# A change to a kernel

A Trainium2 kernel in raw Bass. Each change is traced through the code before it is run; then its result is given, and at the end why.

## The inputs

From the reference program:

~~~python
D_MODEL = 2048
BATCH = 1
SEQ = 256
DEPTH = 1
DEC_BATCH = 8
DEC_SEQ = 1
PAST_LEN = 1024
PAGE_SIZE = 128
N_ATTN_HEADS = 16
HEAD_DIM = 64
ATTN_WIDTH = N_ATTN_HEADS * HEAD_DIM
MOBA_BLOCK = 256
MOBA_TOPK = 3
Q_SWEEP = 16
D_INNER = D_MODEL
SSM_HEADDIM = 64
N_SSM_HEADS = D_INNER // SSM_HEADDIM
N_SSM_GROUPS = 8
D_STATE = 128
CONV_WIDTH = 4
CONV_DIM = D_INNER + 2 * N_SSM_GROUPS * D_STATE
SSD_CHUNK = 128
D_FF = -(-8 * D_MODEL // (3 * 256)) * 256
EPS = 1e-6
IN_PROJ_DIM = 3 * ATTN_WIDTH + D_INNER + CONV_DIM + N_SSM_HEADS + 2 * D_MODEL
kernel_name = "moba_mamba2_gated_parallel_decoder_step"
_drawn_inputs = setup_inputs
def setup_inputs(seed: int = 0) -> dict:
    key = jax.random.key(seed)
    ks = jax.random.split(key, 28)
    f32 = jnp.float32
    n_pages = PAST_LEN // PAGE_SIZE
    n_used = DEC_BATCH * n_pages
    n_phys = n_used + (n_used + 3) // 4
    def nrm(k, shape, scale=1.0):
        return scale * jax.random.normal(k, shape, f32)
    def gain(k, n):
        return 1.0 + 0.05 * jax.random.normal(k, (DEPTH, n), f32)
    page_table = jax.random.permutation(ks[6], n_phys)[:n_used].reshape(DEC_BATCH, n_pages).astype(jnp.int32)
    dt0 = jnp.exp(jax.random.uniform(ks[11], (DEPTH, N_SSM_HEADS), f32, math.log(1e-3), math.log(1e-1)))
    dt_bias = dt0 + jnp.log(-jnp.expm1(-dt0))
    a_log = jnp.log(jax.random.uniform(ks[12], (DEPTH, N_SSM_HEADS), f32, 1.0, 16.0))
    return {
        "x_prompt": nrm(ks[0], (BATCH, SEQ, D_MODEL)),
        "x_sample": nrm(ks[1], (DEC_BATCH, DEC_SEQ, D_MODEL)),
        "cache_k": nrm(ks[2], (DEPTH, n_phys, PAGE_SIZE, N_ATTN_HEADS, HEAD_DIM)),
        "cache_v": nrm(ks[3], (DEPTH, n_phys, PAGE_SIZE, N_ATTN_HEADS, HEAD_DIM)),
        "state_conv": nrm(ks[4], (DEPTH, DEC_BATCH, CONV_WIDTH - 1, CONV_DIM)),
        "state_ssm": nrm(ks[5], (DEPTH, DEC_BATCH, N_SSM_HEADS, SSM_HEADDIM, D_STATE), 0.3),
        "page_table": page_table,
        "norm_mix_pre": gain(ks[7], D_MODEL),
        "w_in": nrm(ks[8], (DEPTH, D_MODEL, IN_PROJ_DIM), D_MODEL ** -0.5),
        "conv_w": nrm(ks[9], (DEPTH, CONV_WIDTH, CONV_DIM), CONV_WIDTH ** -0.5),
        "conv_b": nrm(ks[10], (DEPTH, CONV_DIM), 0.01),
        "dt_bias": dt_bias,
        "a_log": a_log,
        "d_skip": 1.0 + 0.05 * jax.random.normal(ks[13], (DEPTH, N_SSM_HEADS), f32),
        "ssm_norm": gain(ks[14], D_INNER),
        "w_attn_out": nrm(ks[15], (DEPTH, ATTN_WIDTH, D_MODEL), ATTN_WIDTH ** -0.5),
        "w_ssm_out": nrm(ks[16], (DEPTH, D_INNER, D_MODEL), D_INNER ** -0.5),
        "w_out": nrm(ks[17], (DEPTH, D_MODEL, D_MODEL), D_MODEL ** -0.5),
        "norm_mix_post": gain(ks[18], D_MODEL),
        "norm_ffn_pre": gain(ks[19], D_MODEL),
        "w_gate": nrm(ks[20], (DEPTH, D_MODEL, D_FF), D_MODEL ** -0.5),
        "w_up": nrm(ks[21], (DEPTH, D_MODEL, D_FF), D_MODEL ** -0.5),
        "w_down": nrm(ks[22], (DEPTH, D_FF, D_MODEL), D_FF ** -0.5),
        "norm_ffn_post": gain(ks[23], D_MODEL),
    }
def setup_inputs(seed=0):
    import zlib
    import numpy as np
    out = dict(_drawn_inputs(seed))
    spreads = {}
    factors = {'conv_b': 3.569}
    for name, (base, spread) in spreads.items():
        noise = np.random.default_rng([zlib.crc32(name.encode()), seed]).standard_normal(out[name].shape)
        drawn = base * np.exp(spread * noise) if base else spread * noise
        out[name] = __import__('jax').numpy.asarray(drawn.astype(out[name].dtype))
    for name, factor in factors.items():
        out[name] = (out[name] * factor).astype(out[name].dtype)
    return out
~~~

## The kernel

This version passes the check below. Parts that the changes do not touch are left out, as marked.

~~~python
import concourse.bass as bass
from concourse import mybir
from contextlib import ExitStack
fp32 = mybir.dt.float32
f32r = mybir.dt.float32r
i32 = mybir.dt.int32
ALU = mybir.AluOpType
ACT = mybir.ActivationFunctionType
AX = mybir.AxisListType
P = 128
D = 2048
KT = D // P
TP = 256
NB = 8
T = TP + NB
HEADS = 16
HD = 64
AW = HEADS * HD
AT = AW // P
# ... lines 20 to 26 left out
PAST = 1024
PG = 128
NPG = PAST // PG
# ... lines 30 to 40 left out
def bass_hybrid_decoder_layer(nc, a, o):
    ctx = ExitStack()
    with ctx:
        def sem(name):
            return ctx.enter_context(nc.semaphore(name))
        base = (nc.sbuf_base + 63) // 64 * 64
# ... lines 47 to 58 left out
        ones = keep("ones", [P, P])
# ... lines 60 to 62 left out
        hmask = keep("hmask", [P, 8])
# ... lines 64 to 90 left out
        attn = at("attn", [P, AT, T], fp32, A0)
# ... lines 92 to 112 left out
        sc_flat = at("sc_flat", [P, (NPG + 1) * P + HEADS], fp32, S0)
        sc = sc_flat[:, 0:(NPG + 1) * P].rearrange("p (g b h) -> p g b h", b=NB, h=HEADS)
# ... lines 115 to 138 left out
        own_t = at("own_t", [P, NB * AT], fp32, J1 + 5376)
# ... lines 140 to 192 left out
        part = att_st[:, :, :].rearrange("p a b -> p (a b)")
# ... lines 194 to 198 left out
        side = [ctx.enter_context(nc.psum_tensor(f"side{n}", [P, 512], fp32)) for n in range(4)]
# ... lines 200 to 291 left out
        VE = [[155, 160, 166, 171], [177, 182, 187, 192], [198, 204, 209, 214], [220, 225, 229, 233]]
# ... lines 293 to 295 left out
        K_AT = [30 + int(K_PACE * m) for m in range(NB * NPG)]
        V_AT = [x for four in VE for x in four]
        names = (
# ... lines 299 to 303 left out
            "bc_turned bc_out bp_done bd_cp s2_dec s2_sum st_sum st_mul z_tanh u_done qb_in k_mul k_red sm_pe max_dve "
            "p_sub p_exp p_sum p_done v_mm vm_done vs_mm v_cp smp_cp own_done us_done un_sq un_add un_mm un_sd un_mul u_hi u_lo "
            "a_hi_done a_lo_done ao_sum ao_hi ao_lo sq_done tk_acc tk_sum tk_tr ts_dve ts_pe ts_act tk_turned tk_put tk_back tk_sd m_x1 x1_back x1_out x1_in r2_sd "
            "r2_diag r2_mm ff_tanh ff_prod ff_hi ff_lo yo_done y_out dve_self act_self gp_self").split()
        (hi_done, lo_done, mm_done, rows_in, vecs_in, state_in, cs_out, consts_made, cst_t, rows_cp,
# ... lines 309 to 313 left out
         u_done, qb_in, k_mul, k_red, sm_pe, max_dve, p_sub, p_exp, p_sum, p_done, v_mm, vm_done,
         vs_mm, v_cp, smp_cp, own_done, us_done, un_sq, un_add, un_mm, un_sd, un_mul, u_hi, u_lo, a_hi_done, a_lo_done, ao_sum, ao_hi, ao_lo, sq_done, tk_acc, tk_sum,
         tk_tr, ts_dve, ts_pe, ts_act, tk_turned, tk_put, tk_back, tk_sd, m_x1, x1_back, x1_out, x1_in, r2_sd, r2_diag, r2_mm, ff_tanh, ff_prod, ff_hi,
         ff_lo, yo_done, y_out, dve_self, act_self, gp_self) = [sem(n) for n in names]
        free_out = [sem(f"free_out{n}") for n in range(2)]
        gs_out = [sem(f"gs_out{n}") for n in range(2)]
        ct_out = sem("ct_out")
        loaded = [sem(f"loaded{s}") for s in range(LOADS)]
        x_in = [sem(f"x_in{c}") for c in range(3)]
        kv_in = [sem(f"kv_in{s}") for s in range(4)]
        st_in = [sem(f"st_in{s}") for s in range(3)]
        s2_in = [sem(f"s2_in{s}") for s in range(2)]
        s2_out = [sem(f"s2_out{s}") for s in range(2)]
        MASKS = 16
        def rounded(b):
            return w_ff[:, b - EARLY[0]] if b in EARLY else w_hi[:, b % RING]
        def wait(eng, s, v):
            if v > 0:
                eng.wait_ge(s, v)
        def then(eng, ins, s, v):
            ins.then_inc(s, 1)
            eng.wait_ge(s, v)
        def all_freed(eng, kind, i):
            p = at_pair[kind, i]
# ... lines 338 to 349 left out
        def by_head(x):
            return x.rearrange("p (h d) -> p h d", d=HD)
# ... lines 352 to 370 left out
        def value_slot(m, half, e):
            i = (4 * m + 2 * half + e) % 6
            return kv[:, i, :] if i < 4 else more_v[:, i - 4, :]
# ... lines 374 to 389 left out
        def _(sp):
# ... lines 391 to 416 left out
            def page_of(b, g):
                return sp.value_load(pages[0:1, NPG * b + g:NPG * b + g + 1], min_val=0,
                                     max_val=a["cache_k"].shape[1] - 1)
            def conv_state(b):
                if b == 2:
                    sp.wait_ge(gp_self, MASKS + 1)
# ... lines 423 to 426 left out
            def key_loads(b):
                for m in range(NB * NPG):
                    if b != max(K_AT[m] - 6, ROWS[0] + 5):
                        continue
                    n, g = m // NPG, m % NPG
# ... lines 432 to 435 left out
                    if g == 0:
                        wait(sp, k_mul, NPG * (n - 1) + 1)
                        sp.dma_start(qb[:, n % 2, :], q_row[n, :].partition_broadcast(P)).then_inc(qb_in, 16)
                    src = kc[bass.ds(page_of(n, g), 1)].rearrange("g p n -> p (g n)")
                    wait(sp, k_red, m - 3)
                    sp.dma_start(page_slot(m), src).then_inc(kv_in[m % 4], 16)
            def value_loads(b):
                for m in range(16):
                    w, k = m // 4, m % 4
                    for half in range(2):
                        if b != V_AT[m] - (6, 4)[half]:
                            continue
                        if m == 0 and half == 0:
                            sp.wait_ge(k_red, NB * NPG)
                        if m == 1 and half == 0:
# ... lines 451 to 457 stand in the diff
            hs = a["state_ssm"][0].rearrange("b h p n -> b (h p) n")
            ho = o["ssm_sample"][0].rearrange("b h p n -> b (h p) n")
            def state_rows(x, n, r):
                return x[n, r * 512:(r + 1) * 512, :].rearrange("(t p) n -> p t n", p=P)
            def states(b):
                for m in range(4 * NB):
                    r, n = m // NB, m % NB
# ... lines 465 to 514 left out
            def decay_rows(b):
# ... lines 516 to 519 left out
                if b == DT + 23:
                    sp.wait_ge(rows_put, 32)
                    by_half = ex_row.rearrange("(t e) n -> e t n", e=2)
                    for e in range(2):
                        sp.dma_start(scal[e * HD:(e + 1) * HD, :, :], by_half[e].partition_broadcast(HD))\
                            .then_inc(sc_in, 16)
                for g in range(NG):
                    if b == SSD[g]:
                        if g == 0:
                            sp.wait_ge(pv_mm, AT)
# ... lines 530 to 589 left out
            for n in range(LOADS):
                if n == 0:
# ... lines 592 to 594 left out
                    continue
# ... lines 596 to 602 left out
            for n, (j, c) in enumerate(y_order):
                if n == len(y_order) - 2:
                    continue
                cols = slice(j * 512, (j + 1) * 512)
# ... lines 607 to 620 left out
        def _(gp):
# ... lines 622 to 625 left out
            def drained(ins):
                made[1] += 1
                then(gp, ins, gp_self, made[1])
            made_one(gp.memset(ident[:, :], 0.0))
            made_one(gp.affine_select(out=ident[:, :], in_=ident[:, :], compare_op=ALU.not_equal, fill=1.0, base=0,
                                      pattern=[[-1, P]], channel_multiplier=1))
            made_one(gp.memset(eps[:, :], EPS))
            made_one(gp.memset(ones[:, :], 1.0))
# ... lines 634 to 638 left out
            drained(gp.affine_select(out=upper[:, :], in_=ones[:, :], compare_op=ALU.is_ge, fill=0.0, base=0,
                                     pattern=[[1, P]], channel_multiplier=-1))
            drained(gp.memset(cmask[:, :], 0.0))
            drained(gp.affine_select(out=cmask[:, P:TP], in_=cmask[:, P:TP], compare_op=ALU.is_ge, fill=NEGF, base=0,
                                     pattern=[[-1, P]], channel_multiplier=1))
            drained(gp.memset(dmask[:, :], 0.0))
            drained(gp.affine_select(out=dmask[:, :], in_=dmask[:, :], compare_op=ALU.is_equal, fill=NEG, base=0,
                                     pattern=[[-1, 64]], channel_multiplier=1))
            drained(gp.memset(bsel[:, :], 1.0))
            for sign, off in ((1, 0), (-1, 31)):
                drained(gp.affine_select(out=bsel[:, :], in_=bsel[:, :], compare_op=ALU.is_ge, fill=0.0, base=off,
# ... lines 650 to 658 stand in the diff
            gp.wait_ge(vecs_in, 64)
            for h in range(2):
                rows = slice(h * HD, (h + 1) * HD)
                drained(gp.tensor_copy(dskip[rows, :], dsk[rows, h:SH:2]))
            gp.wait_ge(cst_turned, 1)
            gp.wait_ge(rows_cp, 3)
            olds = state_t[:, :, 0:3 * NB].rearrange("p t (b w) -> p t b w", w=3)
            for w in range(3):
                k = conv_k[:, w, :].unsqueeze(2).to_broadcast([P, CT, NB])
                drained(gp.tensor_tensor(out=sp_w[:, w], in0=olds[:, :, :, w], in1=k, op=ALU.mult))
            drained(gp.tensor_tensor(out=sp_w[:, 0], in0=sp_w[:, 0], in1=sp_w[:, 1], op=ALU.add))
            drained(gp.tensor_tensor(out=sp_w[:, 0], in0=sp_w[:, 0], in1=sp_w[:, 2], op=ALU.add))
            bias = conv_bias[:, :].unsqueeze(2).to_broadcast([P, CT, NB])
            then(gp, gp.tensor_tensor(out=spre[:, :, :], in0=sp_w[:, 0], in1=bias, op=ALU.add), spre_done, 1)
            def keys(b):
                for m in range(NB * NPG):
                    if b != K_AT[m]:
                        continue
                    n = m // NPG
                    if m % NPG == 0:
                        gp.wait_ge(qb_in, 16 * (n + 1))
                    gp.wait_ge(kv_in[m % 4], 16 * (m // 4 + 1))
                    for c in range(4):
                        cols = slice(c * 256, (c + 1) * 256)
# ... lines 683 to 688 stand in the diff
                    if d == 5:
                        gp.wait_ge(dt_act, 8)
                        gp.wait_ge(xdt_done, 2 * g + 1)
                        wait(gp, fin_mm, g)
                        wait(gp, y_mm, g)
                        w = dend[:, 0, 4 * g:4 * g + 4].unsqueeze(2).to_broadcast([P, 4, HD])
                        then(gp, gp.tensor_tensor(out=by_head(xw1[:, 0]), in0=by_head(xdt[:, 0]), in1=w, op=ALU.mult),
                             xw_done, 3 * g + 1)
                        w = cdec[:, 4 * g:4 * g + 4].unsqueeze(2).to_broadcast([P, 4, HD])
                        gp.tensor_tensor(out=by_head(xw[:, :]), in0=by_head(xw1[:, 0]), in1=w, op=ALU.mult)\
                            .then_inc(xw_done, 1)
                    if d == 6:
                        gp.wait_ge(xdt_done, 2 * g + 2)
                        w = dend[:, 1, 4 * g:4 * g + 4].unsqueeze(2).to_broadcast([P, 4, HD])
                        gp.tensor_tensor(out=by_head(xw1[:, 1]), in0=by_head(xdt[:, 1]), in1=w, op=ALU.mult)\
                            .then_inc(xw_done, 1)
# ... lines 705 to 710 stand in the diff
                return nc.scalar.activation(out, in_, f, **kw)
            self_count = [0]
            def drained(ins):
                self_count[0] += 1
                then(act, ins, act_self, self_count[0])
            def first_rounding(b):
# ... lines 717 to 720 left out
                elif blk.n == 0 or b == 1:
                    act.wait_ge(loaded[s], 16 * (blk.load // LOADS + 1))
                if b == EARLY[0]:
                    act.wait_ge(a_lo_done, AT)
# ... lines 725 to 815 left out
            def attention(b):
                for i in range(AT):
# ... lines 818 to 837 left out
                    if d == 14:
                        act.wait_ge(pv_mm, i + 1)
                        for n in range(2):
                            func(attn[:, i, n * P:(n + 1) * P], side[2 + n][:, 3 * P:4 * P]).then_inc(attn_cp, 1)
# ... lines 842 to 848 left out
            def ssd(b):
                for g in range(NG):
# ... lines 851 to 860 left out
                    if d in (7, 8):
                        c, own = d - 7, (dec_a[:, :, 0:P], dec_b[:, :, :])[d - 7]
# ... lines 863 to 869 left out
                        func(own, own, ACT.Exp, scale=-1.0).then_inc(e_done, 1)
# ... lines 871 to 892 left out
            def softmax(b):
                if b == SEL + 16:
                    act.wait_ge(p_sub, 1)
                    func(sc[:, :, :, :], sc[:, :, :, :], ACT.Exp, scale=SCALE).then_inc(p_exp, 1)
# ... lines 897 to 916 left out
            def attn_halves(b):
                if b == B_AO - 2:
                    act.wait_ge(v_cp, 4)
                    act.wait_ge(u_lo, KT)
                    for k in range(AT):
                        func(a_hi[:, k, :], attn[:, k, :]).then_inc(a_hi_done, 1)
# ... lines 923 to 931 left out
            def x1_squares(j):
# ... lines 933 to 936 left out
                if j == 0:
                    func(mtok[:, 2, 0:P], x1s, ACT.Square, accum_out=part[:, 8:9]).then_inc(ts_act, 1)
# ... lines 939 to 950 left out
            def evac(pr, i, p):
                par = p % 2
                for n in range(pr.halves):
# ... lines 954 to 965 left out
                    elif pr.kind == "ga":
                        act.wait_ge(k_mul, NB * NPG)
# ... lines 968 to 981 left out
                    elif pr.kind in ("o", "dn"):
                        base = 0 if pr.kind == "o" else KT
                        if i == 7:
                            act.wait_ge(tk_tr, base // 4 + n + 1)
                        if i == 0 and base:
                            act.wait_ge(tk_tr, 4)
                        wait(act, tk_acc, base // KT * 7 + i)
                        if i == 0:
                            wait(act, tk_sum, base // KT)
# ... lines 991 to 1042 left out
        def _(dve):
            v = nc.vector
            self_count = [0]
            def drained(ins):
                self_count[0] += 1
                then(dve, ins, dve_self, self_count[0])
# ... lines 1049 to 1072 left out
            def x_first_lo(k):
                dve.wait_ge(h_hi, k + 1)
                stt(x_lo[:, k, 0:TP], h_bank[0][k % 6][:, 0:TP], gains[:, 0, k:k + 1],
                    x_hi[:, k, 0:TP].bitcast(fp32), ALU.mult, ALU.subtract).then_inc(h_lo, 1)
            def h_lo_of(k, gain, m):
                dve.wait_ge(h_hi, KT * m + k + 1)
                stt(x_lo[:, k, 0:TP], h_bank[m][k % len(h_bank[m])][:, 0:TP], gains[:, gain, k:k + 1],
                    x_hi[:, k, 0:TP].bitcast(fp32), ALU.mult, ALU.subtract).then_inc(h_lo, 1)
# ... lines 1081 to 1091 left out
            for c in range(2):
                dve.wait_ge(x_in[c], 16)
                half = xtok[:, c, 1024:2048]
                drained(stt(junk2[:, c, :], half, 1.0, half, ALU.mult, ALU.mult, accum_out=nsum[:, 1, c:c + 1]))
# ... lines 1096 to 1102 left out
            for n in range(2):
                half = xtok[:, 1, n * 1024:(n + 1) * 1024]
                v.tensor_scalar(half, half, nrs[:, 0, 1:2], None, ALU.mult).then_inc(x_half1, 1)
# ... lines 1106 to 1138 left out
            def token_rows(b):
                for m in range(1, 5):
                    if b == ROWS[m]:
                        half = (m - 1) % 2
                        all_freed(dve, "kv"[m // 3], 2 * half + 1)
                        src, dst, ts = (kT, vT)[m // 3], (k_blocks, v_blocks)[m // 3], slice(4 * half, 4 * half + 4)
                        v.transpose(dst[:, ts, :], src[:, ts, 0:TP]).then_inc(kv_turned, 1)
            def own_scores(b):
                if b == ROWS[2] + 6:
                    dve.wait_ge(row_cp, 2)
                    dve.wait_ge(gp_self, MASKS)
                    own = sc_flat[:, NPG * P:(NPG + 1) * P].rearrange("p (q e) -> p q e", e=2)
                    drained(mul(qk[:, :], srow[:, 0, :], srow[:, 1, :]))
                    drained(v.tensor_reduce(out=own_s[:, :], in_=qk[:, :].rearrange("p (e d) -> p e d", d=HD),
                                            axis=AX.X, op=ALU.add))
                    drained(v.tensor_copy(own, dmask[:, :].unsqueeze(2).to_broadcast([P, 64, 2])))
                    v.tensor_tensor(own[0:64], own[0:64], own_s[:, :].unsqueeze(1).to_broadcast([64, 64, 2]), ALU.add)\
                        .then_inc(own_put, 1)
            def attention(b):
                for i in range(AT):
                    d = b - ATT - 5 * i
                    if d == 4:
                        dve.wait_ge(k_out, KV_OUT)
                        dve.wait_ge(gp_self, MASKS)
# ... lines 1163 to 1226 left out
            def ssd(b):
                for g in range(NG):
                    d = b - SSD[g]
                    if d in (4, 5):
# ... lines 1231 to 1234 left out
                        w = dtok[:, 0, c, 4 * g:4 * g + 4].unsqueeze(2).to_broadcast([P, 4, HD])
                        mul(by_head(xdt[:, c]), by_head(side[2 - c][:, 0:256]), w).then_inc(xdt_done, 1)
                    if d == 10:
                        dve.wait_ge(cb_mm, g + 1)
                        drained(mul(cbm[:, :].rearrange("p (c i) -> p c i", c=2),
                                    side[2][:, :].rearrange("p (c i) -> p c i", c=2)[:, :, 0:P],
                                    upper[:, :].unsqueeze(1).to_broadcast([P, 2, P])))
                        dve.wait_ge(e_done, 2 * g + 2)
                        own, past, late = dec_a[:, :, 0:P], dec_a[:, :, P:TP], dec_b[:, :, :]
                        mul(past, past, side[2][:, P:2 * P].unsqueeze(1).to_broadcast([P, 4, P]))
                        mul(own, own, cbm[:, 0:P].unsqueeze(1).to_broadcast([P, 4, P]))
                        mul(late, late, cbm[:, P:2 * P].unsqueeze(1).to_broadcast([P, 4, P])).then_inc(m_done, 1)
                    if d == Y_AT[g] - SSD[g] + 4:
                        dve.wait_ge(y_mm, g + 1)
                        for t in range(2):
                            x = u[:, 2 * g + t, 0:TP]
                            ins = stt(x, x, dskip[:, 2 * g + t:2 * g + t + 1], side[0][:, t * 256:(t + 1) * 256],
                                      ALU.mult, ALU.add)
                        ins.then_inc(y_done, 1)
            def keys(b):
                for m in range(NB * NPG):
                    if b == K_AT[m] + 2:
                        n, g = m // NPG, m % NPG
                        dve.wait_ge(k_mul, m + 1)
                        v.tensor_reduce(out=sc[:, g, n, :], in_=by_head(page_slot(m)), axis=AX.X, op=ALU.add)\
                            .then_inc(k_red, 1)
            def softmax(b):
                scp = sc[:, :, :, :].rearrange("p g b h -> p g (b h)")
                low, eq, rest = m_w[:, 4, :], m_w[:, 5, :], m_w[:, 6, :]
                every = [P, NPG + 1, P]
# ... lines 1265 to 1270 left out
                if b == SEL + 8:
# ... lines 1272 to 1275 left out
                    drained(v.tensor_scalar(rest, m_w[:, 3, :], -1.0, 1.0, ALU.mult, ALU.add))
# ... lines 1277 to 1280 left out
                if b == SEL + 9:
                    for n in range(NBLK):
                        drop = (rest if n == 0 else m_w[:, n, :]).unsqueeze(1).to_broadcast([P, 2, P])
                        drained(stt(scp[:, 2 * n:2 * n + 2], drop, NEG, scp[:, 2 * n:2 * n + 2], ALU.mult, ALU.add))
                    v.tensor_reduce(out=m_w[:, 5, :], in_=scp.rearrange("p g x -> p x g"), axis=AX.X, op=ALU.max)\
                        .then_inc(max_dve, 1)
                if b == SEL + 12:
                    dve.wait_ge(sm_pe, 3)
                    then(dve, v.tensor_reduce(out=m_w[:, 6, 0:1], in_=side[3][:, 0:P], axis=AX.X, op=ALU.max), max_dve, 4)
                    v.tensor_scalar(m_w[:, 7, :], ident[:, :], m_w[:, 6, 0:1], None, ALU.mult).then_inc(max_dve, 1)
                if b == SEL + 15:
                    dve.wait_ge(sm_pe, 4)
                    v.tensor_tensor(scp, scp, side[3][:, 0:P].unsqueeze(1).to_broadcast(every), ALU.subtract)\
# ... lines 1294 to 1298 left out
                if b == SEL + 20:
                    dve.wait_ge(sm_pe, 5)
                    drained(v.reciprocal(m_w[:, 9, :], side[3][:, 0:P]))
                    drained(mul(scp, scp, m_w[:, 9, :].unsqueeze(1).to_broadcast(every)))
                    own = sc_flat[0:64, NPG * P:(NPG + 1) * P].rearrange("p (q e) -> p e q", e=2)
                    v.tensor_reduce(out=own_p[:, :], in_=own, axis=AX.X, op=ALU.add).then_inc(p_done, 1)
                if b == SEL + 23:
                    dve.wait_ge(sm_pe, 6)
                    dve.wait_ge(smp_cp, 3)
# ... lines 1308 to 1326 stand in the diff
                    if b == STATE[m] + 1:
                        r, n, s = m // NB, m % NB, m % 3
                        dve.wait_ge(st_in[s], 32 * (m // 3 + 1))
                        wait(dve, st_sum, m)
                        c = crows[:, s].unsqueeze(2).to_broadcast([P, 2, 2, P])
                        mul(stx[:, :, :].rearrange("p (g t) n -> p g t n", g=2),
                            st[:, s].rearrange("p (g t) n -> p g t n", g=2), c).then_inc(st_mul, 1)
            def new_states(b):
                for m in range(4 * NB):
                    if b == FS[m] + 1:
                        r, n, s = m // NB, m % NB, m % 2
                        dve.wait_ge(s2_dec, m + 1)
                        for t in range(4):
                            ins = stt(st2[:, s, t, :], brows[:, s, t // 2, :], xdts[:, 4 * r + t, n:n + 1], st2[:, s, t, :],
                                      ALU.mult, ALU.add)
# ... lines 1342 to 1346 left out
            def sample_u(b):
                for r in range(4):
                    if b == max(STATE[NB * r + 7] + 3, evac_at(at_pair["z", 2 * r + 1]) + 1):
                        dve.wait_ge(st_sum, NB * (r + 1))
                        dve.wait_ge(u_done, 4 * r + 4)
                        ts = slice(4 * r, 4 * r + 4)
                        xn = u[:, ts, TP:T]
                        dve.wait_ge(bd_cp, r + 1)
                        ys = ysam[:, ts, :]
                        both = both_t[:, :].rearrange("p (t b) -> p t b", b=NB)
                        by_pair = "p (g t) b -> p g t b"
                        drained(mul(xn, xn, dskip[:, ts].unsqueeze(2).to_broadcast([P, 4, NB])))
                        drained(mul(ys, ys, scal[:, ts, NB:2 * NB]))
                        drained(mul(both.rearrange(by_pair, g=2), xdts[:, ts, :].rearrange(by_pair, g=2),
                                    bcd[:, r].unsqueeze(2).to_broadcast([P, 2, 2, NB])))
                        drained(v.tensor_tensor(ys, ys, both, ALU.add))
                        drained(v.tensor_tensor(xn, xn, ys, ALU.add))
                        drained(mul(xn, xn, zs[:, ts, :]))
                        v.tensor_scalar(xn, xn, 0.5, None, ALU.mult).then_inc(us_done, 1)
# ... lines 1366 to 1369 left out
            def u_norm(b):
# ... lines 1371 to 1373 left out
                for g in range(NG):
# ... lines 1375 to 1378 left out
                    if b == UN[g] + 5:
                        dve.wait_ge(un_sd, g + 1)
                        drained(v.reciprocal(un[:, g % 4, :], un[:, g % 4, :]))
                        for t in (2 * g, 2 * g + 1):
                            stt(u[:, t, :], u[:, t, :], gains[:, 4, t:t + 1], un[:, g % 4, :], ALU.mult, ALU.mult)\
# ... lines 1384 to 1387 left out
            def attn_halves(b):
                if b == B_AO - 2:
                    for k in range(AT):
                        dve.wait_ge(a_hi_done, k + 1)
                        v.tensor_tensor(a_lo[:, k, :], attn[:, k, :], a_hi[:, k, :].bitcast(fp32), ALU.subtract)\
                            .then_inc(a_lo_done, 1)
            def x1_chunk(j, c0=0, c1=512):
                cols = slice(j * 512 + c0, j * 512 + c1)
# ... lines 1396 to 1399 left out
                for c in range(2):
                    m = mtok[:, c, cols] if j < 3 else side[c][:, :]
                    x = x1tok[:, c, cols]
                    stt(x, m, nrs[:, 1, c:c + 1], x, ALU.mult, ALU.add).then_inc(m_x1, 1)
            def sample_columns(i):
                return v.tensor_copy(tmps[:, :, 2 * i:2 * i + 2], tmp[:, :, TP:T].rearrange("p n b -> p b n"))
            def second_norm():
# ... lines 1407 to 1411 left out
                stt(x1s, side[2][:, 0:P], nrs[:, 1, 2:3], x1s, ALU.mult, ALU.add).then_inc(ts_dve, 1)
                x1_chunk(0, P, 512)
                dve.wait_ge(ts_pe, 3)
                mul(hs, side[2][:, 256:384].rearrange("p (b t) -> p t b", t=KT),
                    gains[:, 2, :].unsqueeze(2).to_broadcast([P, KT, NB])).then_inc(ts_dve, 1)
# ... lines 1417 to 1442 left out
            def evac(pr, i, p):
# ... lines 1444 to 1446 left out
                if pr.kind == "z":
                    for n in range(2):
# ... lines 1449 to 1455 left out
                        stt(x, tmp[:, n, 0:TP], 0.5, x, ALU.mult, ALU.mult).then_inc(u_done, 1)
# ... lines 1457 to 1475 left out
                if pr.kind in ("o", "dn") and i < 7:
                    done = (7 if pr.kind == "dn" else 0) + i
                    dve.wait_ge(free_out[par], freed(p))
                    if done == 0:
                        v.tensor_copy(spread.rearrange("p (b t) -> p b t", t=KT),
                                      ident[0:NB, 0:NB].unsqueeze(2).to_broadcast([NB, NB, KT])).then_inc(ts_dve, 1)
# ... lines 1482 to 1553 left out
            for j, c in y_order:
# ... lines 1555 to 1560 left out
                stt(y, f_part(j, c), nrs[:, 3, c:c + 1], y, ALU.mult, ALU.add).then_inc(yo_done, 1)
        @block.tensor
        def _(pe):
            mm = nc.tensor.matmul
# ... lines 1565 to 1569 left out
            def products(b, blk):
# ... lines 1571 to 1585 left out
                if pr.kind == "ao" and fresh:
                    pe.wait_ge(a_lo_done, AT)
# ... lines 1588 to 1607 left out
            def fresh_products(b, blk):
# ... lines 1609 to 1613 left out
                for k in range(KG):
# ... lines 1615 to 1618 left out
                    if x == 10:
                        pe.wait_ge(ts_act, 4)
                        mm(side[2][:, 130:132], same[:, :], part[:, 8:10], start=True, stop=True).then_inc(ts_pe, 1)
# ... lines 1622 to 1670 left out
            def time_steps(b):
# ... lines 1672 to 1677 left out
                if b == DT + 6:
                    pe.wait_ge(dt_dve, 4)
                    pe.wait_ge(gp_self, MASKS)
# ... lines 1681 to 1688 left out
            def attention(b):
                for i in range(AT):
                    d = b - ATT - 5 * i
                    if d == 0:
# ... lines 1693 to 1695 left out
                        heads = [[y[x * HD:(x + 1) * HD, i, :] for y in (attn, kT)] for x in range(2)]
# ... lines 1697 to 1709 left out
                    if d == 10:
                        pe.wait_ge(v_back, 32)
                        pe.wait_ge(pt_cp, 2 * i + 2)
                        heads = [(slice(x * HD, (x + 1) * HD), slice(i * P + x * HD, i * P + (x + 1) * HD))
# ... lines 1714 to 1720 left out
            def ssd(b):
                for g in range(NG):
                    d = b - SSD[g]
                    j = g // 2
                    if b == Y_AT[g]:
                        wait(pe, y_done, g)
                        pe.wait_ge(m_done, g + 1)
                        for t in range(2):
                            heads = [(h, slice(h % 2 * HD, (h % 2 + 1) * HD)) for h in (2 * t, 2 * t + 1)]
                            early, late = slice(t * TP, t * TP + P), slice(t * TP + P, (t + 1) * TP)
                            for h, rows in heads:
                                mm(side[0][rows, early], xdt[:, 0, h * HD:(h + 1) * HD], dec_a[:, h, 0:P],
                                   start=True, stop=True)
                            for h, rows in heads:
                                mm(side[0][rows, late], xw1[:, 0, h * HD:(h + 1) * HD], dec_a[:, h, P:TP],
                                   start=True, stop=False)
                            for h, rows in heads:
                                ins = mm(side[0][rows, late], xdt[:, 1, h * HD:(h + 1) * HD], dec_b[:, h, :],
                                         start=False, stop=True)
                        ins.then_inc(y_mm, 1)
                for g in range(NG):
                    d = b - SSD[g]
                    j = g // 2
                    if d == 0:
                        pe.wait_ge(attn_cp, 2 * AT)
# ... lines 1746 to 1750 left out
                        for c in range(2):
                            cols = slice(c * P, (c + 1) * P)
                            for t in range(2):
                                turn(side[2 - c][:, t * P:(t + 1) * P], u[:, 2 * g + t, cols])
                            if c == 0 and g % 2 == 0:
                                pe.wait_ge(bp_done, j + 1)
                                mm(side[2][:, 384:384 + 2 * NB], ones[:, :], bcp[:, :, :].rearrange("p t b -> p (t b)"),
                                   start=True, stop=True)
                            turn(side[2 - c][:, 256:384], bc_tile(0, g)[:, cols]).then_inc(tr_mm, 1)
                    if d == 6:
                        pe.wait_ge(xdt_done, 2 * g + 2)
                        pe.wait_ge(bt_cp, 2 * g + 2)
                        mm(side[2][:, 0:TP], bc_tile(0, g)[:, 0:P], bc_tile(1, g)[:, 0:TP], start=True, stop=True)
                        mm(side[2][:, TP:TP + P], bc_tile(0, g)[:, P:TP], bc_tile(1, g)[:, P:TP], start=True, stop=True)\
                            .then_inc(cb_mm, 1)
                        pe.wait_ge(xw_done, 3 * g + 3)
                        for t in range(2):
                            out, cols = side[1][:, t * P:(t + 1) * P], slice(t * P, (t + 1) * P)
                            mm(out, xw[:, cols], btok[:, 0, :], start=True, stop=False)
                            ins = mm(out, xw1[:, 1, cols], btok[:, 1, :], start=False, stop=True)
                        ins.then_inc(fin_mm, 1)
            def softmax(b):
                if b in (SEL, SEL + 3):
                    n = (b - SEL) // 3
                    pe.wait_ge(attn_cp, 2 * AT)
                    if n == 0:
                        pe.wait_ge(k_red, NB * NPG)
                        pe.wait_ge(own_put, 1)
                    wait(pe, max_dve, n)
                    mm(side[3][:, :], ones[:, :], sc[:, 4 * n:4 * n + 4].rearrange("p g b h -> p (g b h)"),
# ... lines 1781 to 1784 left out
                if b == SEL + 19:
                    pe.wait_ge(p_done, 1)
                    for e in range(2):
                        ins = mm(side[3][e * HD:(e + 1) * HD, 0:64], own_p[:, e:e + 1].to_broadcast([64, HD]),
                                 ident[0:64, 0:64], start=True, stop=True)
                    ins.then_inc(sm_pe, 1)
                if b == SEL + 11:
                    pe.wait_ge(max_dve, 5)
                    mm(side[3][:, 0:P], ones[:, :], m_w[:, 7, :], start=True, stop=True).then_inc(sm_pe, 1)
                if b == SEL + 16:
                    pe.wait_ge(p_sum, 1)
                    mm(side[3][:, 0:P], ones[:, :], m_w[:, 8, :], start=True, stop=True).then_inc(sm_pe, 1)
            def values(b):
                for m in range(16):
                    if b != V_AT[m]:
                        continue
                    w, k = m // 4, m % 4
                    if k == 0:
                        pe.wait_ge(own_done, 1)
                        wait(pe, v_cp, w)
                    for half in range(2):
# ... lines 1806 to 1818 stand in the diff
                        for k in range(4):
                            ins = mm(side[3][:, 4 * k:4 * k + 4], heads[:, k * P:(k + 1) * P], bsel[:, :],
                                     start=True, stop=True)
                        ins.then_inc(vs_mm, 1)
            def u_norm(b):
                for g in range(NG):
                    if b == UN[g]:
# ... lines 1826 to 1829 left out
                        mm(u_psum(g), ones[:, :], u_sq[:, 2 * (g % 2), :], start=True, stop=True).then_inc(un_mm, 1)
            def token_sums(pr, i, p):
                if pr.kind not in ("o", "dn"):
                    return
                base, par = 0 if pr.kind == "o" else KT, p % 2
                if i == 1 and base == 0:
                    pe.wait_ge(un_sd, NG)
                    pe.wait_ge(v_cp, 4)
                if i == 7:
                    pe.wait_ge(tk_acc, 14 if base else 7)
                    for n, part in enumerate((acc[:, :], sq[:, 0, :], sq[:, 1, :])):
                        if n:
                            pe.wait_ge(sq_done, base + KT - 2 + n)
                        for c in range(2):
                            ins = mm(side[3][:, 2 * c:2 * c + 2], part[:, c * P:(c + 1) * P], ones[:, 0:2],
                                     start=(n == 0 and c == 0), stop=(n == 2), skip_group_check=True)
                    ins.then_inc(tk_sum, 1)
                if i >= 6:
                    pe.wait_ge(free_out[par], freed(p))
                    for n in range(2):
                        t = 2 * i + n
                        cols = slice(t % 4 * P, t % 4 * P + P)
# ... lines 1852 to 1854 left out
                if pr.kind == "o" and i == 1:
                    pe.wait_ge(ts_dve, 1)
                    mm(side[2][:, 0:P], spread, spread, start=True, stop=True).then_inc(ts_pe, 1)
                if i == 7:
                    pe.wait_ge(ts_dve, 6 if base else 2)
                    pe.wait_ge(ts_act, 1)
                    rep = mtok[:, 2, 2 * P:3 * P] if pr.kind == "o" else same[:, :]
                    mm(side[2][:, 128:130], rep, ones[:, 0:2], start=True, stop=True, skip_group_check=True)
                    turn(side[2][:, 0:P], tmps[:, :, :].rearrange("p b t -> p (b t)")).then_inc(ts_pe, 1)
                if pr.kind == "o" and i == 7:
# ... lines 1865 to 1867 left out
                    for k in range(8):
                        mm(gemm_ps[fresh][:, 0:TP], w_hi[:, B_FF % RING, k % KG], moving, start=True, stop=True)
                    for k in range(3):
# ... lines 1871 to 1874 left out
                        for e in range(2):
                            mm(gemm_ps[fresh][:, 0:TP], w_hi[:, B_FF % RING, e], moving, start=True, stop=True)
            def ff_norm(b):
                if b == B_FF + 5:
                    pe.wait_ge(r2_diag, 1)
                    for c in range(3):
                        cols = P if c < 2 else NB
                        ins = mm(side[0][:, c * P:c * P + cols], ones[:, :], rdiag[:, c, 0:cols], start=True, stop=True)
                    ins.then_inc(r2_mm, 1)
            def side_work(b):
# ... lines 1885 to 1889 left out
                values(b)
# ... lines 1891 to 1920 left out
~~~

## The check

Each version is built for the chip and then run in the instruction-level simulator with its race detector on. The run must end, and the outputs must be finite and agree with the reference within bounds. A version can fail by a data race, a semaphore race, a deadlock, NaN or inf, wrong values, a read of memory that it has not written, or a refusal by the build. The simulator fills memory that was never written with NaN and refuses most reads of bytes that still belong to an earlier tile. The race detector takes semaphore waits and drains, with what follows from them, as order. Queue order serves between TensorE's matmuls and transposes, except in the row-tile case below; on another engine it does not order a compute instruction's write after an earlier compute instruction's read, whatever the distance. It also counts as data races, when nothing orders them, two engines on one PSUM bank and 32-partition quadrant, reads included; two matmuls from different row tiles of one tiling mode into one bank and quadrant; and two Pool instructions in which different Q7 cores both read or both write the same 16 partitions, the cores being counted from each operand's start partition. A wait on an engine's compute instruction covers its earlier compute instructions. Most reads of SBUF or PSUM bytes last written under another tensor's name are refused, padding included.

## Change 1, to the kernel above

~~~diff
--- before.py
+++ after.py
@@ -451,7 +451,11 @@
                             sp.wait_ge(p_done, 1)
                         wait(sp, v_mm, m - 1 + half)
                         if k == 1 and half == 0:
-                            wait(sp, vs_mm, w)
+                            wait(sp, vs_mm, 2 * w)
+                        elif m > 1 or half:
+                            s = 2 * m + half - 3
+                            if s >= 0:
+                                sp.wait_ge(k_red, NB * NPG + 7 * (s // NPG) + s % NPG + 1)
                         for e in range(2):
                             src = vc[bass.ds(page_of(2 * w + e, 2 * k + half), 1)].rearrange("g p n -> p (g n)")
                             sp.dma_start(value_slot(m, half, e), src).then_inc(kv_in[2 * (m % 2) + half], 16)
@@ -650,9 +654,11 @@
                                          pattern=[[-sign * 32, 4]], channel_multiplier=sign))
             drained(gp.memset(hmask[:, :], 0.0))
             drained(gp.memset(sc_end[:, :], 0.0))
-            for off in (0, 32, 72, 104):
-                drained(gp.affine_select(out=hmask[:, :], in_=hmask[:, :], compare_op=ALU.not_equal, fill=1.0,
-                                         base=-off, pattern=[[-1, 8]], channel_multiplier=1))
+            for n in range(4):
+                for e in range(2):
+                    heads = hmask[:, 4 * e:4 * e + 4]
+                    drained(gp.affine_select(out=heads, in_=heads, compare_op=ALU.not_equal, fill=1.0, base=-36 * n,
+                                             pattern=[[-1, 4]], channel_multiplier=1))
             gp.wait_ge(loaded[0], 16)
             drained(gp.memset(state_b[:, :, :], 0.0))
             gp.dma_start(o["conv_sample"][0, :, 0:2, :], a["state_conv"][0, :, 1:3, :]).then_inc(cs_out, 16)
@@ -683,6 +689,21 @@
                         ins = gp.tensor_tensor(out=page_slot(m)[:, cols], in0=page_slot(m)[:, cols],
                                                in1=qb[:, n % 2, cols], op=ALU.mult)
                     ins.then_inc(k_mul, 1)
+            def values(b):
+                for m in range(16):
+                    for half in range(2):
+                        if b != V_AT[m] - (3, 0)[half]:
+                            continue
+                        page = value_slot(m, half, 1)
+                        if m == 0 and half == 0:
+                            gp.wait_ge(p_done, 1)
+                        gp.wait_ge(kv_in[2 * (m % 2) + half], 256 + 32 * (m // 2 + 1))
+                        for c in range(4):
+                            cols = slice(c * 256, (c + 1) * 256)
+                            p = sc[:, 2 * (m % 4) + half, 2 * (m // 4) + 1, 4 * c:4 * c + 4].unsqueeze(2)
+                            ins = gp.tensor_tensor(out=by_head(page[:, cols]), in0=by_head(page[:, cols]),
+                                                   in1=p.to_broadcast([P, 4, HD]), op=ALU.mult)
+                        ins.then_inc(k_mul, 1)
             def ends(b):
                 for g in range(NG):
                     d = b - SSD[g]
@@ -705,6 +726,7 @@
             for b in range(END):
                 keys(b)
                 ends(b)
+                values(b)
         @block.scalar
         def _(act):
             def func(out, in_, f=ACT.Copy, **kw):
@@ -1308,19 +1330,28 @@
                     mul(own_t[:, :], smp[:, 2, :], side[3][:, 0:64])\
                         .then_inc(own_done, 1)
             def values(b):
+                for m in range(16):
+                    for half in range(2):
+                        w, g = m // 4, 2 * (m % 4) + half
+                        if b != V_AT[m] + (-1, 2)[half] or g == 0:
+                            continue
+                        page, s = value_slot(m, half, 1), 2 * m + half - 1
+                        dve.wait_ge(k_mul, NB * NPG + 2 * m + half + 1)
+                        if g > 1:
+                            dve.wait_ge(k_red, NB * NPG + 7 * w + g - 1)
+                        v.tensor_tensor(page, page, value_slot(s // 2, s % 2, 1), ALU.add).then_inc(k_red, 1)
                 for w in range(4):
                     if b == VE[w][3] + 4:
-                        dve.wait_ge(v_mm, 4 * (w + 1))
+                        dve.wait_ge(vs_mm, 2 * w + 1)
                         own = hmask[:, :].unsqueeze(2).to_broadcast([P, 8, HD])
                         mul(by_head(value_slot(4 * w + 3, 1, 0)[:, 0:512]), by_head(side[3][:, :]), own).then_inc(vm_done, 1)
                     if b == VE[w][3] + 7:
-                        dve.wait_ge(vs_mm, w + 1)
-                        for h in range(2):
-                            bs = slice(2 * w, 2 * w + 2)
-                            ts = slice(4 * h, 4 * h + 4)
-                            part = side[3][:, 0:16].rearrange("p (k q) -> p k q", q=4)[:, :, 2 * h:2 * h + 2]
-                            ins = v.tensor_tensor(attn[:, ts, TP + 2 * w:TP + 2 * w + 2], part, own_t[:, :].rearrange("p (b t) -> p t b", t=AT)[:, ts, bs],
-                                                  ALU.add)
+                        dve.wait_ge(vs_mm, 2 * w + 2)
+                        for e in range(2):
+                            n = 2 * w + e
+                            part = side[3][:, 8 * e:8 * e + 8].rearrange("p (k q) -> p q k", k=2)
+                            own = own_t[:, n * AT:(n + 1) * AT].rearrange("p (q k) -> p q k", k=2)
+                            ins = v.tensor_tensor(attn[:, :, TP + n].rearrange("p (q k) -> p q k", k=2), part, own, ALU.add)
                         ins.then_inc(v_cp, 1)
             def states(b):
                 for m in range(4 * NB):
@@ -1806,13 +1837,19 @@
                         g = 2 * k + half
                         pe.wait_ge(kv_in[2 * (m % 2) + half], 256 + 32 * (m // 2 + 1))
                         for n in range(4):
-                            e, part = n % 2, n // 2
-                            first_col = (g * NB + 2 * w + e) * HEADS
-                            ins = mm(side[3][32 * n:32 * n + 32, :], sc_flat[:, first_col:first_col + 32],
-                                     value_slot(m, half, e)[:, part * 512:(part + 1) * 512],
+                            first_col = (g * NB + 2 * w) * HEADS
+                            ins = mm(side[3][32 * n:32 * n + 32, 0:256], sc_flat[:, first_col:first_col + 32],
+                                     value_slot(m, half, 0)[:, n * 256:(n + 1) * 256],
                                      start=(g == 0), stop=(g == NPG - 1), skip_group_check=True)
                     ins.then_inc(v_mm, 1)
                 for w in range(4):
+                    if b == VE[w][3] + 1:
+                        pe.wait_ge(k_red, NB * NPG + 7 * (w + 1))
+                        for n in range(4):
+                            ins = mm(side[3][32 * n:32 * n + 32, 256:512], ones[:, 0:32],
+                                     value_slot(4 * w + 3, 1, 1)[:, n * 256:(n + 1) * 256], start=True, stop=True,
+                                     skip_group_check=True)
+                        ins.then_inc(vs_mm, 1)
                     if b == VE[w][3] + 3:
                         heads = value_slot(4 * w + 3, 1, 0)
                         pe.wait_ge(vm_done, w + 1)
~~~

### Trace

1. Hunks in order.
   - SP value loads: the `k == 1` wait becomes `vs_mm` 2w, and other pages gain a `k_red` wait. Touches `kv`/`more_v` slots.
   - Pool setup: `hmask` is built by 8 drained selects instead of 4. Touches `gp_self`.
   - Pool `values`: multiplies the e=1 page by `sc`, 32 more `k_mul`.
   - Pool loop calls it.
   - DVE `values`: 28 adds on `k_red`, new `vs_mm` values, new `attn` write layout.
   - PE `values`: e=0 products in `side[3][.., 0:256]`, a ones matmul into columns 256:512, `vs_mm` twice per w.

2. Slot reuse on SP. Page s = 2m+half has e=0 slot (2s)%6 and e=1 slot (2s+1)%6, so page s overwrites page s-3. The last reader of page s-3's e=1 slot is the add of page s-2.
   - m=1, half=1: s-3=0, wait 64+0+0+1=65, the add of g=1, which reads page 0.
   - m=4, half=1: s-3=6, wait 71, the seventh add.
   - m=4, half=0: s-3=5, wait 70.
   - m=5, half=0: s-3=7, whose last reader is the ones matmul. The wait is `vs_mm` 2, which covers it and the head matmul on the e=0 scratch.
   - m=15, half=1: s-3=28, w'=3, g'=4, wait 64+21+5=90, the add of g=5.
   - The e=0 slots keep `wait(sp, v_mm, m - 1 + half)`. Reuse closes.

3. Load semaphores. Keys leave 256 on each `kv_in`, and values add 32 per page, so Pool's `256 + 32 * (m // 2 + 1)` matches PE's. Page s+4 uses the same semaphore. Its load waits for the add of page s+2, which follows Pool's wait for page s, and for `v_mm`, which follows PE's. At k=1, half=0, `vs_mm` stands in for the `k_red` wait. No wait can be met by a later load.

4. Pool and DVE counts. Pool visits V-3 and V: 152, 155, 157, 160, ..., 226, 229, 230, 233, in page order, so page s raises `k_mul` to 65+s, which is what DVE waits for. DVE visits V-1 and V+2 in page order. For g=1 both operands are Pool products covered by `k_mul`. For g=2 the wait is 64+7w+1, the previous add. For g=7 it is 64+7w+6. PE waits 64+7(w+1). `p_done` follows the drained final multiply of `sc`, so Pool's read of `sc` is ordered. All Pool operands are SBUF at partition 0, so each Q7 core keeps its own partitions.

5. Does the arithmetic hold? Quadrant n gets value columns 256n..256n+255, heads 4n..4n+3. The row for head 4n+j is 32n+4n+j = 36n+j, and `base=-36 * n` with pattern -1 marks exactly that row at column j. The ones matmul puts the e=1 sum in every row, so the same mask serves columns 4:8. Head matmul k=2e+k' gives column 4k+q for head 4q+2k'+(c//64), so tile 2q+k'. The DVE view `"p (k q) -> p q k"` over 8e:8e+8 and `attn` tile `(q k)` agree, and `own_t` keeps its (b t) order. Values are right.

6. PSUM. Groups with `start=(g == 0)` run in separate quadrants. The ones matmul's `start=True` clears bits over the bank in its quadrant, not data, as the Trainium skill's PSUM page states, and the e=0 group has ended by then. DVE waits `vs_mm` 2w+1, which also covers the earlier products. All 512 columns of the four quadrants are written. The next w waits for `v_cp`. No bank conflict appears.

7. Could the new waits cycle? PE at VE+1=172 waits for DVE at 173, a lead of one. The passing code has that lead at SEL+11 against SEL+12. SP at 225 waits for DVE at 227. Key loads have SP at K_AT[m]-6 waiting for DVE at K_AT[m-4]+2, a similar lead if the pace is near 1.5. `K_PACE` and the main weight loop are left out, so this is not proved for every block. No cycle shows in the printed lines.

8. Setup count on `gp_self`. `drained` adds one each time. With h hidden drained calls among the left-out lines, the old order was:
   - `upper` 1+h
   - `cmask` 2+h, 3+h
   - `dmask` 4+h, 5+h
   - `bsel` 6+h to 8+h
   - `hmask` memset 9+h
   - `sc_end` 10+h
   - four selects 11+h to 14+h
   - `state_b` memset 15+h

   With h=2 the masks end at exactly `MASKS = 16` and the `state_b` memset is 17, exactly the value in `sp.wait_ge(gp_self, MASKS + 1)` inside `conv_state` at b=2. The name and the number fit a wait for the zeroing before DMAs put convolution state rows into that tensor.

9. Does that wait survive? The diff adds four drained selects and leaves `MASKS = 16`. The selects are now 11+h to 18+h and the `state_b` memset is 19+h, so 21 for h=2. Value 17 is reached inside the `hmask` loop for h=0, 1 or 2. SP is therefore released before Pool's `gp.wait_ge(loaded[0], 16)` and before `drained(gp.memset(state_b[:, :, :], 0.0))`. The DMA's target lines (423 to 426) are left out, so its being `state_b` is inferred from the position of the count. If so, the DMA write and the Pool memset touch the same bytes with nothing between them. The DMA page of the Trainium skill makes a completion semaphore the order for dependent DMAs, but no printed wait holds SP's issue until the memset ends.

10. Other readers of 16. DVE `own_scores` needs `dmask` at 5+h, `attention` needs `cmask`, and PE at DT+6 waits the same value. Tensors built before `hmask` stay covered. `hmask` itself, now complete at 18+h, is first read on DVE after a `vs_mm` wait whose chain passes through Pool's `k_mul`, so it is ordered. Only the `MASKS + 1` use loses what it covered.

11. Weighing. The value path, its counts and its layout close. The fault met first is at b=2: the stale count no longer covers the `state_b` memset. Depending on timing the memset could also erase loaded rows, but the race detector reports the missing order first. A schedule deadlock from step 7 is a smaller possibility. The forecast is a data race between SP's state load and the Pool memset.

Verdict before the run: it fails with a data race (chance of passing: 9 in 100).

### Result

The version failed with a data race.

~~~text
RaceCondition: Single-core race (core 0)
WRITE(state_b_123) without proper synchronization with prior op WRITE(state_b_123) which is Pool instruction #32, but this WRITE is only synchronized with Pool instructions through #30. The current op is SDMA packets on HWDGE queue of SP (qSPDynamicHW) engines 0,1,2,3,4,5,6,7,8,9,10,11 (#9 on engine 0).
Prior Instruction I-3210 :  PL Memset wait:S[loaded0]>=16 out=[dt.float32@state_b_123_set:[[1024, 128], [1, 1024]]] mode=Const constant=0  update:S[gp_self]++1
Current Instruction I-181 :  SP DMACopy wait:S[gp_self]>=17 out=[dt.float32@state_b_123_set:[[1024, 24], [32, 32], [1, 32]]] in=[dt.float32@in_state_conv_set:[[128, 768], [1, 1], [1, 32]]] queue=qSPDynamicHW mode=Copy oob_is_err=True cce_op=AluOpType.bypass single_packet=False ant_dge_precooked=False  update:S[state_in]+=16
~~~

## Trying a fix

Steps 8 and 9 found this fault. Pool's memset of `state_b` (#32) is unordered before SP's DMA write, whose wait is `S[gp_self]>=17`, the stale `MASKS + 1`. Four extra drained selects shift every later count, so `MASKS` is raised by four; one constant mends every printed wait.

~~~diff
--- before.py
+++ after.py
@@ -325,5 +325,5 @@
         s2_in = [sem(f"s2_in{s}") for s in range(2)]
         s2_out = [sem(f"s2_out{s}") for s in range(2)]
-        MASKS = 16
+        MASKS = 20
         def rounded(b):
             return w_ff[:, b - EARLY[0]] if b in EARLY else w_hi[:, b % RING]
~~~

With `MASKS = 20` SP waits for 21, the old 17 plus the four added increments, so the memset precedes the state load whatever the hidden count. The waits of DVE and PE rise to 20, all reached before Pool waits for `loaded[0]`, so they bring no cycle. A left-out wait with a literal count could still be stale. The larger risk is a deadlock in the new value path, through the waits of step 7, which this race would have hidden. Chance of passing: 77 in 100.

The patched version passed the check.

The run confirms that the raised constant restores the order, and the value path passes with it; the patched version was not run on a chip. It cures the fault and gives up no part of the change. The plain `MASKS` waits rise with it. The forecast's "all reached before Pool waits for `loaded[0]`" is a guess at left-out lines: it needs two hidden drained calls, as step 8 inferred, and the pass does not prove that number. With none, value 20 would be the first `dskip` copy, which follows Pool's waits for `loaded[0]` and `vecs_in`.

## Why change 1 failed

A wait for a count orders only what precedes the increment that meets it; the code's `drained` helper and the message show that rule. Before the change, the `MASKS + 1` wait covered the zeroing of `state_b`. The message's "through #30" is not derived from the printed lines. If #30, #31 and #32 are consecutive drained calls and #30 makes value 17, the memset makes value 19, which means no hidden drained call, not two.

A chip would be exposed too. The semaphore wait is the only printed order between SP's DMA and Pool, so a late memset can zero loaded rows.

The trace in hindsight. Steps 8 and 9 decided it. Step 8 inferred two hidden drained calls; the passing `MASKS = 20` fits that, but would also fit none or one, and the numbers in the message point to none. In that case the old value 17 was met by the second `dskip` copy, which follows the memset in Pool's order, and not by the memset itself. With any of these the memset, at 19+h, comes after value 17, so the cause stands. Step 9 guessed that the load left out writes `state_b`; the message confirms it.

Step 10 is false in "Only the `MASKS + 1` use loses what it covered". With the two inferred calls, the plain waits at 16 used to cover the last `hmask` select and after the change reach only the fourth of eight; with no hidden call they reach the sixth, so the sentence is false either way. No printed reader of `hmask` is harmed, since the `k_mul` chain orders it.

Step 7 rested on omitted `K_PACE` and loop lines. The patched version keeps the same value waits and ran to its end, so the deadlock doubt is settled for the simulator only.

To carry over. When a change adds or removes calls that increment a counted semaphore, recount every later wait on it, including those written as a constant plus an offset, and name the instruction that each value now reaches.
